# A change to a kernel

A Trainium2 kernel in raw Bass. Each change is traced through the code before it is run; then its result is given, and at the end why.

## The inputs

From the reference program:

~~~python
D_MODEL = 1024
BATCH = 1
SEQ = 256
DEPTH = 2
GRID_W = 64
CTX_LEN = 256
HEAD_DIM = 64
A_HEADS = 8
A_KV_HEADS = 2
A_WINDOW = 128
A_BLOCK = 128
B_HEADS = 8
NA_ROWS = 8
NA_COLS = 16
QA_W = A_HEADS * HEAD_DIM
KVA_W = A_KV_HEADS * HEAD_DIM
QKVB_W = B_HEADS * HEAD_DIM
EVEN_SPLITS = (QA_W, QA_W + KVA_W, QA_W + 2 * KVA_W, QA_W + 2 * KVA_W + QKVB_W, QA_W + 2 * KVA_W + 2 * QKVB_W)
EVEN_IN = QA_W + 2 * KVA_W + 3 * QKVB_W
EVEN_OUT = (A_HEADS + B_HEADS) * HEAD_DIM
C_HEADS = 16
C_Q_RANK = 384
C_KV_RANK = 256
C_NOPE = 64
C_ROPE = 32
C_V = 64
C_IN = C_Q_RANK + C_KV_RANK + C_ROPE
C_OUT = C_HEADS * C_V
Q_BLOCK = 128
D_FF = 4 * D_MODEL
N_EVEN = (DEPTH + 1) // 2
N_ODD = DEPTH // 2
ROPE_THETA = 10000.0
NORM_EPS = 1e-6
NEG_INF = -1e30
DEPTH_2 = 1
EPS = 1e-6
DN_HEADS = 4
DN_DK = 128
DN_DV = 128
DN_KEY = DN_HEADS * DN_DK
DN_VAL = DN_HEADS * DN_DV
DN_CONV = 3
CHUNK = 64
SC_WIDTH = 512
SC_CONV = 3
FN_GROUPS = 4
FN_GROUP_DIM = 128
N_BRANCH = 3
def setup_inputs(seed=0):
    out = dict(first_inputs(seed))
    for name, value in second_inputs(seed + 1).items():
        if name != "x":
            out[name + "_2"] = value
    return out
def setup_inputs(seed=0):
    import zlib
    import numpy as np
    out = dict(_drawn_inputs(seed))
    spreads = {}
    factors = {'norm_mix': 6.616,
     'a_q_norm': 8.0,
     'a_k_norm': 8.0,
     'a_sink': 8.0,
     'b_q_norm': 8.0,
     'b_k_norm': 8.0,
     'b_rpb': 8.0,
     'o_qa_norm': 8.0,
     'o_kva_norm': 6.375,
     'o_qn_nope': 8.0,
     'o_qn_rope': 8.0,
     'o_kn_nope': 8.0,
     'o_kn_rope': 8.0,
     'ctx_2': 52.552,
     'c_ctx_2': 64.0,
     'b_mod_2': 4.518,
     'norm1_g_2': 8.0,
     'dn_a_log_2': 3.57,
     'dn_dt_bias_2': 2.796,
     'dn_onorm_g_2': 200.0,
     'b_gate_2': 22.071,
     'norm2_g_2': 64.0,
     'final_g_2': 28.005,
     'w_fn_out_2': 5.574}
    for name, (base, spread) in spreads.items():
        noise = np.random.default_rng([zlib.crc32(name.encode()), seed]).standard_normal(out[name].shape)
        drawn = base * np.exp(spread * noise) if base else spread * noise
        out[name] = jnp.asarray(drawn.astype(out[name].dtype))
    for name, factor in factors.items():
        out[name] = (out[name] * factor).astype(out[name].dtype)
    return out
~~~

## The kernel

This version passes the check below. Parts that the changes do not touch are left out, as marked.

~~~python
from contextlib import ExitStack
import numpy as np
import concourse.bass as bass
from concourse import mybir
F32 = mybir.dt.float32
F32R = mybir.dt.float32r
ALU = mybir.AluOpType
ACT = mybir.ActivationFunctionType
AX = mybir.AxisListType
P = 128
D = 1024
DC = D // P
LAT = 256
TOK = 512
# ... lines 15 to 17 left out
GRID = 64
HD = 64
EVEN_HEADS = 16
MLA_HEADS = 16
MLA_QK = 96
# ... lines 23 to 26 left out
SIDES = 2
EPS = 1e-6
MASKED = -1e30
LEVELS = [1, 2, 4, 8, 16, 32, 64]
PART = 8
PARTS = 3
MAIN_BANKS = 5
# ... lines 34 to 39 stand in the diff
        out[name] = slice(at, at + n)
        at += n
    return out, at
PARAMS, N_PARAMS = columns(
    [("cond0", 16), ("cond2", 16), ("ada_b0", 96), ("ada_b1", 96), ("ada_b2", 96),
     ("norms0", 32), ("norms1", 32), ("norms2", 32),
     ("gain_even", 13), ("sink", 8),
     ("gain_cq", 3), ("gain_ckv", 2), ("gain_q96", 1), ("gain_kn", 1), ("gain_kr", 1),
# ... lines 48 to 55 stand in the diff
def rope_tables(dims):
    half = dims // 2
    quarter = half // 2
    inv = 10000.0 ** (-np.arange(quarter, dtype=np.float32) / quarter)
    t = np.arange(LAT)
    cos, sin = np.zeros((dims, LAT)), np.zeros((dims, LAT))
    swap = np.zeros((dims, dims))
    for part, pos in enumerate((t // GRID, t % GRID)):
        ang = pos[None, :].astype(np.float32) * inv[:, None].astype(np.float32)
        for second in range(2):
            rows = part * half + second * quarter + np.arange(quarter)
            cos[rows], sin[rows] = np.cos(ang), np.sin(ang)
        a = part * half + np.arange(quarter)
        swap[a, a + quarter] = -1.0
        swap[a + quarter, a] = 1.0
    return cos, sin, swap
def const_arrays():
    i, j = np.arange(P)[:, None], np.arange(P)[None, :]
    shared = np.zeros((P, N_SHARED), np.float32)
    shared[:, SHARED["ident"]] = i == j
    shared[:, SHARED["ones"]] = 1.0
# ... lines 77 to 83 stand in the diff
    scale = HD ** 0.5
    q, k = np.arange(LAT)[:, None], np.arange(LAT)[None, :]
    window = np.where(np.abs(q - k) <= 128, 0.0, MASKED * scale)
    first = np.clip(q % GRID - 8, 0, GRID - 16)
    near = np.where((k % GRID >= first) & (k % GRID < first + 16), 0.0, MASKED * scale)
# ... lines 89 to 98 stand in the diff
    rot = np.zeros((P, MLA_QK))
    rot[64:96, 64:96] = swap.T
    c1[:, C1["rot96"]] = rot
    c2 = np.zeros((P, N_C2), np.float32)
# ... lines 103 to 105 left out
    same = [i // s == j // s for s in LEVELS]
# ... lines 107 to 127 left out
def build(nc, dram, out):
    with ExitStack() as ctx:
# ... lines 130 to 132 left out
        def sem(name):
            if name not in sems:
                sems[name] = ctx.enter_context(nc.semaphore(name))
            return sems[name]
# ... lines 137 to 149 left out
        root = sb("root", 2, TOK)
# ... lines 151 to 159 left out
        eps = shared[:, SHARED["eps"]]
# ... lines 161 to 163 left out
        def k0(name):
            s = C0[name]
            return consts[:, c0_at + s.start:c0_at + s.stop]
        def k1(name):
            s = C1[name]
            return consts[:, c1_at + s.start:c1_at + s.stop]
# ... lines 170 to 185 left out
        qk = take(13, TOK)
        v0 = take(4, 640)
        near = take(8, 2 * LAT)
        prob = [take(TOK) for _ in range(6)]
# ... lines 190 to 192 left out
        q1 = take(MLA_HEADS, LAT)
# ... lines 194 to 196 left out
        ckv = take(2, TOK)
        krope = take(TOK)
        prob1 = [take(TOK) for _ in range(5)]
        probT1 = [take(TOK) for _ in range(4)]
# ... lines 201 to 220 left out
        for name, chunks, width in (("mlp0", 8, TOK), ("mlp1", 16, LAT), ("ffn", FF2 // P, LAT)):
            first = placed[0] + (0 if name == "ffn" else 3 * TOK)
# ... lines 223 to 258 left out
        Xb, VN, KD, BV, S = ([work[:, (2 * n + d) * 512:(2 * n + d + 1) * 512] for d in range(2)] for n in range(5))
# ... lines 260 to 272 left out
        def filled(eng, tag):
            b, _, n = groups[tag]
            eng.wait_ge(psum_filled[b], n + 1)
        def drained(eng, tag):
            b, n, _ = groups[tag]
            eng.wait_ge(psum_drained[b], n + 1)
        def bank(tag):
            return banks[groups[tag][0]]
        def free(tag):
            return psum_drained[groups[tag][0]]
        def columns512(a):
            return a.rearrange("p a b -> p (a b)").rearrange("p (k c) -> p k c", c=512)
        def even_units():
            units = []
            for c in range(8):
                for t in range(4):
                    for hf in range(2):
# ... lines 290 to 293 left out
                        if t >= 2:
                            bias = None
                        elif a:
                            bias = k0("window")[:, t * LAT:(t + 1) * LAT]
                        else:
                            bias = near[:, 2 * (c - 4) + hf, t * LAT:(t + 1) * LAT]
# ... lines 300 to 317 left out
        ATT = {
            "even": dict(units=even_units(), scale=HD ** -0.5, prob=prob, probT=probT, width=TOK, lag=4),
            "odd": dict(units=odd_units(), scale=MLA_QK ** -0.5, prob=prob1, probT=probT1, width=LAT, lag=4),
        }
        ADA_BATCHES = [(0, 0, 4), (0, 4, 12), (1, 0, 12), (2, 0, 5), (2, 5, 12)]
        ADA_ORDER = [(batch, n, blk) for batch, (n, lo, hi) in enumerate(ADA_BATCHES) for blk in range(lo, hi)]
        ADA_ENDS = [sum(hi - lo for _, lo, hi in ADA_BATCHES[:batch + 1]) for batch in range(len(ADA_BATCHES))]
        ADA_START, ADA_ATT = 4, 25
# ... lines 326 to 344 stand in the diff
                     [("even", c) for c in (0, 1, 2, 3, 12)]),
            "uq": ([q1[0:MLA_QK, i, :] for i in range(MLA_HEADS)], slice(0, MLA_QK), k1("rot96")[0:MLA_QK, :],
                   k1("cos96"), k1("sin96"), rtmp1, [("uq", i) for i in range(MLA_HEADS)]),
            "kr": ([krope[64:96, 0:LAT]], slice(64, 96), k1("rot96")[64:96, 64:96],
                   k1("cos96"), k1("sin96"), rtmp1, [("kr", 0)]),
# ... lines 350 to 355 left out
        def _(pe):
            mm = nc.tensor.matmul
            def open_group(tag, which=None):
                if which is None:
                    g = opened[0]
                    opened[0] += 1
                    b, n = g % MAIN_BANKS, g // MAIN_BANKS
                else:
                    b = SIDE_BANKS + which % 2
                    n = sum(1 for t in groups.values() if t[0] == b)
                groups[tag] = (b, n, n)
                if which is not None:
                    groups[tag] = (b, n, closed[which % 2])
                if n:
                    pe.wait_ge(psum_drained[b], n)
                return banks[b]
            def close(ins, tag):
                if groups[tag][0] >= SIDE_BANKS:
                    closed[groups[tag][0] - SIDE_BANKS] += 1
                ins.then_inc(psum_filled[groups[tag][0]], 1)
# ... lines 376 to 402 left out
            def split_linear(name, blocks, hi, lo, width, tag, before=None, lead=False):
# ... lines 404 to 413 left out
                for blk in blocks:
                    stream.append([name, blk, None])
                    first = m
# ... lines 417 to 452 left out
            def ada_block():
# ... lines 454 to 461 left out
                window = slice(ADA_WIDE - SIDES - row, 2 * ADA_WIDE - SIDES - row)
                for k in range(DC):
                    strip = slice(k % 4 * ADA_WIDE, (k % 4 + 1) * ADA_WIDE)
# ... lines 465 to 476 left out
            def norm(name, width, fill=True):
# ... lines 478 to 480 left out
                mm(b[:, 0:width], ones, sq_sum[:, 0:width], start=True, stop=False)
                if fill:
                    ada_block()
                pe.wait_ge(sem(f"{name}_sq"), DC)
                close(mm(b[:, 0:width], ones, sq[:, (DC - 1) % 2, 0:width], start=False, stop=True), t)
            def mean_of(name, i):
                it = ITEMS[name][i]
                pe.wait_ge(sem(f"{name}_sq"), i + 1)
                t = (name, "mean", i)
# ... lines 490 to 495 stand in the diff
                t = (name, "rot", i)
                b = open_group(t)
                close(mm(b[rows, 0:LAT], swap, acts[i], start=True, stop=True), t)
            def attention(name):
# ... lines 500 to 502 left out
                nprob, nprobT = len(a["prob"]), len(a["probT"])
                for p in range(n + lag + 1):
                    if p < n:
                        pair = [units[2 * p], units[2 * p + 1]]
# ... lines 507 to 570 left out
            items = ITEMS["even"]
            for blk in range(3):
                w = take_block("even_in", blk)
                for mi in range(4):
                    i = blk * 4 + mi
                    product(("even", i), DC, lambda k: w[:, k, mi * P:(mi + 1) * P], lambda k: h[:, k, :],
# ... lines 577 to 595 stand in the diff
            pe.wait_ge(sem("even_roped"), 5)
            pe.wait_ge(sem("near_ready"), 1)
            for t in range(4):
                drained(pe, ("va", t))
                drained(pe, ("vb", t))
            attention("even")
            linear("even_out", lambda k: h[:, k, :], TOK,
                   lambda k: drained(pe, ("even", "o", k)))
# ... lines 604 to 615 left out
            for name, n, width in (("cq", 3, LAT), ("ckv", 2, TOK)):
                t = (name, "ss")
                b = open_group(t, which=n)
                for i in range(n):
                    pe.wait_ge(sem(f"{name}_sq"), i + 1)
# ... lines 621 to 624 left out
            product(("kr", 0), DC, lambda k: w[:, k, P:P + 32], lambda k: h[:, k, :], rows=slice(64, 96))
            release_block(("kr", 0))
            mean_of("kr", 0)
            pe.wait_ge(sem("cq_scaled"), 3)
            for blk in range(2):
                w = take_block("uq", blk)
                for hi in range(8):
                    i = blk * 8 + hi
                    product(("uq", i), 3, lambda k: w[:, k, hi * MLA_QK:(hi + 1) * MLA_QK], lambda k: cq[:, k, :],
# ... lines 634 to 660 stand in the diff
            pe.wait_ge(sem("kr_copied"), MLA_HEADS)
            for i in range(8):
                drained(pe, ("uv", i))
            attention("odd")
# ... lines 665 to 736 left out
            for n in range(8):
# ... lines 738 to 741 left out
                if d == 0:
                    heads(("kk", t), lambda hd: kT[:, hd, t * P:(t + 1) * P], lambda hd: kT[:, hd, t * P:(t + 1) * P],
                          which=0)
# ... lines 745 to 837 left out
        def _(sp):
            def load(dst, src, s):
                sp.dma_start(dst, src).then_inc(sem(s), 16)
# ... lines 841 to 854 left out
        def _(act):
            A = nc.scalar.activation
            def load(dst, src, s):
                act.dma_start(dst, src).then_inc(sem(s), 16)
# ... lines 859 to 865 left out
            def norm(name, width, chunk_ready, shift, presplit=0):
                A(warm[:, :], eps, ACT.Sqrt)
                for c in range(DC):
# ... lines 869 to 873 left out
                    dst = sq[:, c % 2, 0:width] if c else sq_sum[:, 0:width]
                    A(dst, x[:, c, 0:width], ACT.Square).then_inc(sem(f"{name}_sq"), 1)
                t = (name, "ss")
                filled(act, t)
                A(root[:, 0, 0:width], bank(t)[:, 0:width], ACT.Sqrt, bias=eps, scale=1.0 / D).then_inc(free(t), 1)
                if shift is not None:
                    norm_shift(name, width, *shift)
            def norm_shift(name, width, n, at):
                for c in range(DC):
                    for s in range(width // LAT):
                        act.wait_ge(sem(f"{name}_m"), c * (width // LAT) + s + 1)
                        cols = slice(s * LAT, (s + 1) * LAT)
                        ins = A(h[:, c, cols], h[:, c, cols], ACT.Identity, bias=mod[n][:, at + c, s:s + 1])
                    ins.then_inc(sem(f"{name}_h"), 1)
            def ada_copy(batch):
                act.wait_ge(sem("ada_used"), ADA_ENDS[batch])
# ... lines 890 to 895 stand in the diff
                if i >= 2:
                    filled(act, (name, "mean", i - 2))
                A(sq[it["rows"], i % 2, 0:it["w"]], bank(it["tag"])[it["rows"], 0:it["w"]], ACT.Square)\
                    .then_inc(sem(f"{name}_sq"), 1)
            def item_root(name, i):
                it = ITEMS[name][i]
                t = (name, "mean", i)
                filled(act, t)
                if i >= 2:
                    drained(act, ITEMS[name][i - 2]["tag"])
                A(root[it["rows"], i % 2, 0:it["w"]], bank(t)[it["rows"], 0:it["w"]], ACT.Sqrt,
                  bias=eps[it["rows"], :]).then_inc(free(t), 1)
            def copy_out(tag, dst, width=TOK):
                filled(act, tag)
                A(dst, bank(tag)[:, 0:width], ACT.Copy).then_inc(free(tag), 1)
            split = [0]
            def split_until(end):
                while split[0] < end:
# ... lines 914 to 918 left out
                    A(split_part(w_hi, q), raw_part(q), ACT.Copy).then_inc(sem("w_hi_ready"), 1)
# ... lines 920 to 926 left out
            def mlp(name, width, func, end):
# ... lines 928 to 930 left out
                def high(f):
# ... lines 932 to 934 left out
                    A(HID[name][0][:, f % keep, :], relu[name][:, f % 3, 0:width], ACT.Copy).then_inc(sem(f"{name}_hidhi"), 1)
                for step, i in mlp_groups(name):
# ... lines 937 to 944 left out
                    ins.then_inc(free(tag) if name == "ffn" else sem(f"{name}_relu"), 1)
# ... lines 946 to 952 left out
            def attention(name):
# ... lines 954 to 957 left out
                for i in range(n + lag + 1):
                    if name == "even" and i % 2 == 0 and i // 2 - 1 in ada_ended:
                        ada_copy(ada_ended[i // 2 - 1])
                    if i < n:
# ... lines 962 to 966 left out
                        A(a["prob"][i % nprob][:, 0:u["n"]], bank(t)[:, 0:u["n"]], ACT.Exp, bias=stat[:, 1, i:i + 1],
                          scale=a["scale"], accum_out=stat[:, 2, i:i + 1]).then_inc(free(t), 1)
                        if u["sink"] is not None:
                            A(stat[:, 3, i:i + 1], par("sink")[:, u["sink"]:u["sink"] + 1], ACT.Exp,
                              bias=stat[:, 1, i:i + 1]).then_inc(sem("sink_exp"), 1)
                    if lag <= i < n + lag:
# ... lines 973 to 978 left out
                        A(a["probT"][j % nprobT][:, 0:w], bank(t)[:, 0:w], ACT.Copy).then_inc(free(t), 1)
            norm("mix0", TOK, lambda e, c: e.wait_ge(sem("x_in"), 16), None)
            ada_copy(0)
            load(consts[:, 0:N_C0], dram["c0"], "c0_in")
            norm_shift("mix0", TOK, 0, 0)
            for i in range(13):
                if i == 3:
# ... lines 986 to 998 stand in the diff
            norm("mlp0", TOK, lambda e, c: drained(e, ("even_out", c)), None, PARTS)
            split_norm("mlp0", TOK, 0, 24)
            mlp("mlp0", TOK, ACT.Relu, parts_before("mlp_down0"))
# ... lines 1002 to 1004 left out
            for name, n, width, rank in (("cq", 3, LAT, Q_RANK), ("ckv", 2, TOK, KV_RANK)):
                for i in range(n):
# ... lines 1007 to 1009 left out
                    if name == "ckv":
                        filled(act, ("cq", "ss"))
                    A(sq[:, i % 2, 0:width], bank((name, i))[:, 0:width], ACT.Square).then_inc(sem(f"{name}_sq"), 1)
            for at, (name, width, rank) in enumerate((("cq", LAT, Q_RANK), ("ckv", TOK, KV_RANK))):
                t = (name, "ss")
                filled(act, t)
                A(root[:, at, 0:width], bank(t)[:, 0:width], ACT.Sqrt, bias=eps, scale=1.0 / rank).then_inc(free(t), 1)
            item_square("kr", 0)
# ... lines 1018 to 1041 stand in the diff
            norm("mlp1", LAT, lambda e, c: drained(e, ("odd_out", c)), None, PARTS)
            split_norm("mlp1", LAT, 1, 24)
            mlp("mlp1", LAT, ACT.Relu, parts_before("mlp_down1"))
            def mix2_ready(e, c):
# ... lines 1046 to 1049 left out
            A(beta, gsum[:, :, 0:8], ACT.Sigmoid).then_inc(sem("gate_parts"), 1)
            A(dtmp[:, 1], dtmp[:, 1], ACT.Exp, scale=-1.0).then_inc(sem("act_chain"), 1)
            A(decay[:, 0:8], par("a_log"), ACT.Exp).then_inc(sem("gate_parts"), 1)
            act.wait_ge(sem("act_chain"), 1)
            A(dtmp[:, 2], dtmp[:, 1], ACT.Ln, bias=1.0).then_inc(sem("gate_parts"), 1)
            for i in range(12):
                name, dst, width = (("k", kT, TOK), ("v", vT, TOK), ("q", qT, LAT))[i // 4]
                act.wait_ge(sem("conv"), i + 1)
                A(dst[:, i % 4, 0:width], conv[:, i % 3, 0:width], ACT.Silu).then_inc(sem(f"{name}_silu"), 1)
            for i in range(4):
                filled(act, ("z", i))
                A(zs[:, i, :], bank(("z", i))[:, 0:LAT], ACT.Silu).then_inc(free(("z", i)), 1)
            for t in range(4):
                filled(act, ("vt", t))
                A(vtok[t], bank(("vt", t))[:, :].rearrange("p (a b) -> p a b", b=LAT), ACT.Copy).then_inc(free(("vt", t)), 1)
            for i in range(9):
                if i < 8:
# ... lines 1067 to 1071 left out
                    A(sq[:, i % 2, 0:width], src, ACT.Square).then_inc(sem("l2_sq"), 1)
                if i:
# ... lines 1074 to 1078 left out
                    A(root[:, j % 2, 0:width], bank(("l2", j))[:, 0:width], ACT.Sqrt, bias=eps)\
                        .then_inc(free(("l2", j)), 1)
# ... lines 1081 to 1085 left out
            A(eG, G, ACT.Exp).then_inc(sem("G_exp"), 1)
            A(eGL, tG, ACT.Exp).then_inc(sem("G_exp"), 1)
            A(eKD, dtmp[:, 0], ACT.Exp).then_inc(sem("G_exp"), 1)
# ... lines 1089 to 1095 left out
            for t in range(4):
                for d in range(2):
                    n = 2 * t + d
                    act.wait_ge(sem("zA"), n + 1)
                    for hd in range(DN_HEADS):
                        ins = A(zA[:, d, hd * P:(hd + 1) * P], zA[:, d, hd * P:(hd + 1) * P], ACT.Exp,
                                bias=G[:, t, 4 * d + hd:4 * d + hd + 1], scale=-1.0)
                    ins.then_inc(sem("decayA"), 1)
                    if t < 2:
                        act.wait_ge(sem("zB"), n + 1)
                        for hd in range(DN_HEADS):
                            ins = A(zB[:, d, hd * P:(hd + 1) * P], zB[:, d, hd * P:(hd + 1) * P], ACT.Exp,
                                    bias=nG[:, t, 4 * d + hd:4 * d + hd + 1])
# ... lines 1109 to 1129 left out
            for c in range(DC):
                A(gate_hi[:, c, :], h[:, c, 0:LAT], ACT.Copy).then_inc(sem("gate_in_hi"), 1)
            for i in range(24):
                split_until(min(parts_before("gate"), PART_END[("gate", i)] + PARTS))
                filled(act, ("gate", i))
                A(gates[:, i, :], bank(("gate", i))[:, 0:LAT], ACT.Sigmoid, bias=par("b_gate")[:, i:i + 1])\
                    .then_inc(free(("gate", i)), 1)
            for i in range(5):
                if i < 4:
# ... lines 1139 to 1141 left out
                    A(sq[:, i % 2, 0:LAT], onT[:, i, :], ACT.Square).then_inc(sem("on_sq"), 1)
                if i:
# ... lines 1144 to 1146 left out
                    A(root[:, (i - 1) % 2, 0:LAT], bank(("on", i - 1))[:, 0:LAT], ACT.Sqrt, bias=eps, scale=1.0 / P)\
                        .then_inc(free(("on", i - 1)), 1)
# ... lines 1149 to 1157 left out
        def _(dve):
            V = nc.vector
            count = [0]
            def link(ins):
                count[0] += 1
                ins.then_inc(sem("vector_chain"), 1)
                dve.wait_ge(sem("vector_chain"), count[0])
            def ada_bias(batch):
# ... lines 1166 to 1170 left out
                V.tensor_tensor(mod[n][:, at, :].rearrange("p (b m) s -> p b m s", m=4), got,
                                par(f"ada_b{n}").rearrange("p (b m s) -> p b m s", m=4, s=SIDES)[:, lo:hi, :, :], ALU.add)\
                    .then_inc(free(t), 1)
# ... lines 1174 to 1189 left out
            def residual(name, n, at, width, presplit=0):
                for c in range(DC):
# ... lines 1192 to 1194 left out
                    filled(dve, t)
                    for s in range(width // LAT):
                        cols = slice(s * LAT, (s + 1) * LAT)
                        ins = V.scalar_tensor_tensor(out=x[:, c, cols], in0=bank(t)[:, cols],
# ... lines 1199 to 1204 stand in the diff
                r = root[it["rows"], i % 2, 0:it["w"]]
                link(V.reciprocal(r, r))
                for n, (rows, gain, dst) in enumerate(it["outs"]):
                    ins = V.scalar_tensor_tensor(out=dst, in0=bank(it["tag"])[rows, 0:it["w"]], scalar=gain,
                                                 in1=root[rows, i % 2, 0:it["w"]], op0=ALU.mult, op1=ALU.mult)
                    ins.then_inc(sem(f"{name}_part"), 1)
                dve.wait_ge(sem(f"{name}_part"), (i + 1) * len(it["outs"]))
                V.engine_nop().then_inc(sem(f"{name}_scaled"), 1)
                V.engine_nop().then_inc(free(it["tag"]), 1)
            def rope(name, i):
                acts, rows, _, cos, sin, tmp, src = ROPE[name]
                t = (name, "rot", i)
                filled(dve, t)
                if i >= 2:
                    dve.wait_ge(sem(f"{name}_roped"), i - 1)
                V.tensor_tensor(tmp[rows, i % 2, :], bank(t)[rows, 0:LAT], sin[rows, :], ALU.mult)\
                    .then_inc(free(t), 1)
            def attention(name):
# ... lines 1223 to 1226 left out
                for i in range(n + lag + 2):
# ... lines 1228 to 1235 left out
                            ins = V.tensor_scalar(stat[:, 1, i:i + 1], stat[:, 0, i:i + 1], -a["scale"], None, ALU.mult)
                        else:
                            ins = V.tensor_scalar(stat[:, 1, i:i + 1], stat[:, 0, i:i + 1], -a["scale"],
                                                  nsink[:, u["sink"]:u["sink"] + 1], ALU.mult, ALU.min)
# ... lines 1240 to 1251 left out
                    if i >= lag + 2 and units[i - lag - 2]["last"]:
                        c = units[i - lag - 2]["c"]
                        dve.wait_ge(sem(f"{name}_pv"), i - lag - 1)
                        V.tensor_copy(h[:, c, 0:a["width"]], bank((name, "o", c))[:, 0:a["width"]])\
                            .then_inc(free((name, "o", c)), 1)
# ... lines 1257 to 1289 left out
            def mlp(name, width, end, n):
# ... lines 1291 to 1297 left out
                for step, i in mlp_groups(name):
                    if step == "up":
# ... lines 1300 to 1306 left out
                        V.tensor_tensor(relu[name][:, i % 3, 0:width], bank(tb)[:, 0:width], relu[name][:, i % 3, 0:width],
                                        ALU.mult).then_inc(free(tb), 1)
                        drained(dve, tb)
                        V.engine_nop().then_inc(sem(f"{name}_full"), 1)
# ... lines 1311 to 1314 left out
                    else:
# ... lines 1316 to 1323 left out
                        ins.then_inc(free(t), 1)
            nsink = stat[:, 3, 56:64]
            V.memset(cond[:, :, :, :], 0.0).then_inc(sem("cond_zero"), 1)
            dve.wait_ge(sem("consts_in"), 32)
            dve.wait_ge(sem("x_in"), 16)
            norm_root("mix0", TOK)
            ada_bias(0)
# ... lines 1331 to 1339 stand in the diff
                        ins = V.scalar_tensor_tensor(out=near[:, hd, :], in0=near[:, hd, :], scalar=HD ** 0.5,
                                                     in1=k0("near"), op0=ALU.mult, op1=ALU.add)
                    link(ins)
                    V.engine_nop().then_inc(sem("near_ready"), 1)
            for i in range(5):
                rope("even", i)
            attention("even")
# ... lines 1347 to 1354 left out
            for at, (name, n, width, dst) in enumerate((("cq", 3, LAT, cq), ("ckv", 2, TOK, ckv))):
                drained(dve, (name, "ss"))
                link(V.reciprocal(root[:, at, 0:width], root[:, at, 0:width]))
                for i in range(n):
                    t = (name, i)
                    link(V.scalar_tensor_tensor(out=dst[:, i, :], in0=bank(t)[:, 0:width],
                                                scalar=par(f"gain_{name}")[:, i:i + 1], in1=root[:, at, 0:width],
                                                op0=ALU.mult, op1=ALU.mult))
# ... lines 1363 to 1380 stand in the diff
            split_norm("mlp1", LAT, 1, 24)
            mlp("mlp1", LAT, parts_before("mlp_down1"), 1)
            ada_gains(2, 0)
# ... lines 1384 to 1387 left out
            for t in range(4):
                filled(dve, ("ba", t))
                V.tensor_copy(gsum[:, t, :], bank(("ba", t))[:, 0:16]).then_inc(free(("ba", t)), 1)
# ... lines 1391 to 1401 left out
            V.engine_nop().then_inc(sem("g_ready"), 1)
# ... lines 1403 to 1419 left out
            for i in range(12):
# ... lines 1421 to 1427 left out
                V.engine_nop().then_inc(sem("conv"), 1)
                V.engine_nop().then_inc(free(t), 1)
            sc_taps = par("conv_sc").rearrange("p (c t) -> p c t", t=3)
            def short_conv(i):
                filled(dve, ("sx", i))
                drained(dve, ("scc", i))
                V.tensor_tensor(sc_tmp[:, 0, :], bank(("sx", i))[:, 0:LAT], scx[:, i, :], ALU.mult)\
                    .then_inc(free(("sx", i)), 1)
# ... lines 1436 to 1438 left out
            def short_gate(i):
                drained(dve, ("sb", i))
                link(V.tensor_tensor(scx[:, i, :], scx[:, i, :], scb[:, i, :], ALU.mult))
                V.engine_nop().then_inc(sem("sc_ready"), 1)
# ... lines 1443 to 1450 left out
            for t in range(4):
                filled(dve, ("G", t))
                V.tensor_copy(gsum[:, t, :], bank(("G", t))[:, 0:16]).then_inc(free(("G", t)), 1)
# ... lines 1454 to 1458 left out
            V.engine_nop().then_inc(sem("G_parts"), 1)
# ... lines 1460 to 1467 left out
            def spread(m):
                return m.unsqueeze(1).to_broadcast([P, DN_HEADS, P])
            def masked_sums(n):
# ... lines 1471 to 1474 left out
                V.engine_nop().then_inc(sem("zA"), 1)
                if t < 2:
                    link(V.tensor_tensor(by_head(zB[:, d, :]), by_head(bank(tg)[:, :]), spread(k2(f"offT{d}")),
                                         ALU.subtract))
                    V.engine_nop().then_inc(sem("zB"), 1)
                V.engine_nop().then_inc(free(tg), 1)
            def decayed(n):
# ... lines 1482 to 1485 left out
                dst = Amat[:, t, :] if d == 0 else zC
# ... lines 1487 to 1491 left out
                if d:
                    V.engine_nop().then_inc(free(tk), 1)
                    V.tensor_tensor(Amat[:, t, :], Amat[:, t, :], zC, ALU.add).then_inc(sem("A_ready"), 1)
                    dve.wait_ge(sem("A_ready"), t + 1)
                if t < 2:
# ... lines 1497 to 1499 left out
                    if d:
                        V.engine_nop().then_inc(free(tq), 1)
# ... lines 1502 to 1508 left out
            def take_off(n):
                li, t = divmod(n, 4)
                filled(dve, ("tt", li, t))
                V.tensor_tensor(Y[:, t, :], Y[:, t, :], bank(("tt", li, t))[:, :], ALU.subtract)\
                    .then_inc(free(("tt", li, t)), 1)
# ... lines 1514 to 1538 left out
            for s in range(4):
                for d in range(2):
# ... lines 1541 to 1548 left out
                    dst = Xb[d] if s == 0 else BV[d]
# ... lines 1550 to 1553 left out
                    if s == 0:
                        V.engine_nop().then_inc(sem("X_ready"), 1)
                    if s < 3:
# ... lines 1557 to 1559 left out
                        V.engine_nop().then_inc(sem("KD_ready"), 1)
                if s:
                    for d in range(2):
# ... lines 1563 to 1569 left out
                        V.engine_nop().then_inc(free(("ks", d, s)), 1)
                        V.engine_nop().then_inc(sem("X_ready"), 1)
                for d in range(2):
                    t = SCAN[d][s]
                    if t < 2:
# ... lines 1575 to 1580 left out
                        V.engine_nop().then_inc(free(("o1", d, s)), 1)
                for d in range(2):
                    t = SCAN[d][s]
                    if s < 3:
# ... lines 1585 to 1587 left out
                                ins = V.tensor_copy(S[d][:, hs(hd)], bank(("S", d, s))[:, hs(hd)])
# ... lines 1589 to 1593 left out
                        V.engine_nop().then_inc(free(("S", d, s)), 1)
                    if t < 2:
                        filled(dve, ("o2", d, s))
                        link(V.tensor_tensor(otok[:, t, :], otok[:, t, :], bank(("o2", d, s))[:, :], ALU.add))
                        V.engine_nop().then_inc(free(("o2", d, s)), 1)
            V.engine_nop().then_inc(sem("o_ready"), 1)
            V.engine_nop().then_inc(sem("o_ready"), 1)
            ada_bias(4)
            for t in range(2):
                filled(dve, ("oT", t))
                V.tensor_copy(onT[:, :, t * P:(t + 1) * P], by_head(bank(("oT", t))[:, :])).then_inc(free(("oT", t)), 1)
# ... lines 1605 to 1616 left out
            for at, name in ((8, "sc_out"), (16, "fn_out"), (0, "dn_out")):
                for c in range(DC):
# ... lines 1619 to 1621 left out
                    V.tensor_tensor(gates[:, at + c, :], gates[:, at + c, :], bank(t)[:, 0:LAT], ALU.mult)\
                        .then_inc(free(t), 1)
# ... lines 1624 to 1636 left out
            for c in range(DC):
                V.scalar_tensor_tensor(out=h[:, c, 0:LAT], in0=x[:, c, 0:LAT], scalar=par("final_g")[:, c:c + 1],
                                       in1=root[:, 0, 0:LAT], op0=ALU.mult, op1=ALU.mult).then_inc(sem("result"), 1)
        @block.gpsimd
        def _(pool):
            def rope(name, i):
                acts, rows, _, cos, _, tmp, src = ROPE[name]
                t = (name, "rot", i)
                filled(pool, t)
                pool.wait_ge(sem(f"{name}_scaled"), src[i][1] + 1)
                nc.gpsimd.tensor_tensor(acts[i], acts[i], cos[rows, :], ALU.mult).then_inc(sem(f"{name}_cos"), 1)
                pool.wait_ge(sem(f"{name}_cos"), i + 1)
                drained(pool, t)
                nc.gpsimd.tensor_tensor(acts[i], acts[i], tmp[rows, i % 2, :], ALU.add)\
                    .then_inc(sem(f"{name}_roped"), 1)
                pool.wait_ge(sem(f"{name}_roped"), i + 1)
            def add_squares(name, width):
                for c in range(1, DC - 1):
                    pool.wait_ge(sem(f"{name}_sq"), c + 1)
                    if c > 1:
                        pool.wait_ge(sem(f"{name}_added"), c - 1)
                    nc.gpsimd.tensor_tensor(sq_sum[:, 0:width], sq_sum[:, 0:width], sq[:, c % 2, 0:width], ALU.add)\
                        .then_inc(sem(f"{name}_added"), 1)
            add_squares("mix0", TOK)
            for i in range(5):
# ... lines 1662 to 1671 stand in the diff
                nc.gpsimd.tensor_copy(k1h[64:96, hd, :], krope[64:96, :]).then_inc(sem("kr_copied"), 1)
            add_squares("mlp1", LAT)
            add_squares("mix2", TOK)
            drained(pool, ("vt", 3))
# ... lines 1676 to 1683 left out
            def spread(name, li):
# ... lines 1685 to 1715 left out
def kernel(**inputs):
# ... lines 1717 to 1726 left out
        return np.repeat(column(v), 2, axis=1)
# ... lines 1728 to 1734 left out
        return np.stack([column(u), column(v)], axis=2).reshape(P, -1)
# ... lines 1736 to 1783 left out
    near = a["b_rpb"][0][:, dr, dc].reshape(8, 2, P, LAT).transpose(2, 0, 1, 3).reshape(P, 8, 2 * LAT)
# ... lines 1785 to 1796 left out
~~~

## The check

Each version is built for the chip and then run in the instruction-level simulator with its race detector on. The run must end, and the outputs must be finite and agree with the reference within bounds. A version can fail by a data race, a semaphore race, a deadlock, NaN or inf, wrong values, a read of memory that it has not written, or a refusal by the build. The simulator fills memory that was never written with NaN and refuses most reads of bytes that still belong to an earlier tile.

## Change 1, to the kernel above

~~~diff
--- before.py
+++ after.py
@@ -34,6 +34,7 @@
 ADA_BANK = 5
 SIDE_BANKS = 6
 ADA_WIDE = 32
+STRIP = 32
 def columns(sizes):
     at, out = 0, {}
     for name, n in sizes:
@@ -48,8 +49,8 @@
      ("conv_qkv", 36), ("conv_sc", 12), ("a_log", 8), ("dt_bias", 8), ("onorm", 1),
      ("b_gate", 24), ("final_g", 8)])
 SHARED, N_SHARED = columns([("ident", P), ("ones", P), ("eps", 1), ("fold", ADA_WIDE)])
-C0, N_C0 = columns([("pair", P), ("rot", P), ("cos", LAT), ("sin", LAT), ("window", 2 * LAT), ("near", 2 * LAT)])
-C1, N_C1 = columns([("pair", P), ("mean96", MLA_QK), ("rot96", MLA_QK), ("cos96", LAT), ("sin96", LAT)])
+C0, N_C0 = columns([("avg", STRIP), ("spread", P), ("rot", P), ("cos", LAT), ("sin", LAT), ("window", 2 * LAT), ("near", 2 * LAT)])
+C1, N_C1 = columns([("avg", STRIP), ("spread", P), ("avg96", STRIP), ("spread96", MLA_QK), ("mean_kr", STRIP), ("rot96", MLA_QK), ("cos96", LAT), ("sin96", LAT)])
 C2, N_C2 = columns([("until0", P), ("until1", P), ("off0", P), ("off1", P), ("offT0", P), ("offT1", P),
                     ("between", P * len(LEVELS)), ("within", P * len(LEVELS)),
                     ("dft_tok", 4 * LAT), ("dft_cos", P), ("dft_nsin", P)])
@@ -77,7 +78,8 @@
     shared[:, SHARED["eps"]] = EPS
     shared[:, SHARED["fold"]] = np.tile(np.eye(ADA_WIDE), (P // ADA_WIDE, 1))
     c0 = np.zeros((P, N_C0), np.float32)
-    c0[:, C0["pair"]] = (i // HD == j // HD) / HD
+    strip, spread = np.arange(STRIP)[None, :], (i % STRIP == j // HD).astype(np.float32)
+    c0[:, C0["avg"]], c0[:, C0["spread"]] = (i // HD == strip) / HD, spread
     cos, sin, swap = rope_tables(HD)
     c0[:, C0["cos"]], c0[:, C0["sin"]] = np.tile(cos, (2, 1)), np.tile(sin, (2, 1))
     c0[:, C0["rot"]] = np.kron(np.eye(2), swap).T
@@ -89,10 +91,11 @@
     for name, m in (("window", window), ("near", near)):
         c0[:, C0[name]] = m.reshape(2, P, LAT).transpose(1, 0, 2).reshape(P, 2 * LAT)
     c1 = np.zeros((P, N_C1), np.float32)
-    c1[:, C1["pair"]] = (i // HD == j // HD) / HD
-    mean = np.zeros((P, MLA_QK))
-    mean[:64, :64], mean[64:96, 64:96] = 1 / 64, 1 / 32
-    c1[:, C1["mean96"]] = mean
+    c1[:, C1["avg"]], c1[:, C1["spread"]] = (i // HD == strip) / HD, spread
+    mean = np.zeros((P, STRIP))
+    mean[:64, 0], mean[64:96, 1] = 1 / 64, 1 / 32
+    c1[:, C1["avg96"]], c1[:, C1["spread96"]] = mean, spread[:, :MLA_QK]
+    c1[:, C1["mean_kr"]] = 1 / 32
     cos, sin, swap = rope_tables(32)
     c1[:64, C1["cos96"]] = 1.0
     c1[64:96, C1["cos96"]], c1[64:96, C1["sin96"]] = cos, sin
@@ -326,19 +329,24 @@
         ada_steps = [5 * j // 4 for j in range(ADA_ATT)]
         ada_ended = {ada_steps[ADA_ENDS[batch] - ADA_START - 1]: batch for batch in (1, 2, 3)}
         def even_items():
-            return [dict(tag=("even", i), rows=slice(0, P), w=TOK, mat=k0("pair"), scale=1.0,
+            return [dict(tag=("even", i), rows=slice(0, P), w=TOK, avg=k0("avg"), spread=k0("spread"), share=1,
+                         squares=prob, raw=qk[:, i, :],
                          outs=[(slice(0, P), par("gain_even")[:, i:i + 1], qk[:, i, :])]) for i in range(13)]
         def q_items():
-            return [dict(tag=("uq", i), rows=slice(0, MLA_QK), w=LAT, mat=k1("mean96")[0:MLA_QK, :], scale=1.0,
+            return [dict(tag=("uq", i), rows=slice(0, MLA_QK), w=LAT, avg=k1("avg96")[0:MLA_QK, :], spread=k1("spread96"),
+                         share=2, squares=prob1, raw=q1[0:MLA_QK, i, :],
                          outs=[(slice(0, MLA_QK), par("gain_q96")[0:MLA_QK, :], q1[0:MLA_QK, i, :])])
                     for i in range(MLA_HEADS)]
         def k_items():
-            return [dict(tag=("uk", i), rows=slice(0, P), w=TOK, mat=k1("pair"), scale=1.0,
+            raws = probT1 + prob1[4:]
+            return [dict(tag=("uk", i), rows=slice(0, P), w=TOK, avg=k1("avg"), spread=k1("spread"), share=1,
+                         squares=prob1, raw=raws[i % RAWS],
                          outs=[(slice(hf * HD, hf * HD + HD), par("gain_kn")[hf * HD:hf * HD + HD, :],
                                 k1h[0:HD, 2 * i + hf, :]) for hf in range(2)]) for i in range(8)]
         def kr_items():
-            return [dict(tag=("kr", 0), rows=slice(64, 96), w=TOK, mat=k1("mean96")[64:96, 64:96], scale=1.0,
+            return [dict(tag=("kr", 0), rows=slice(64, 96), w=TOK, mat=k1("mean_kr")[64:96, :],
                          outs=[(slice(64, 96), par("gain_kr")[64:96, :], krope[64:96, :])])]
+        RAWS = 5
         ITEMS = {"even": even_items(), "uq": q_items(), "uk": k_items(), "kr": kr_items()}
         ROPE = {
             "even": ([qk[:, c, 0:LAT] for c in (0, 1, 2, 3, 12)], slice(0, P), k0("rot"), k0("cos"), k0("sin"), rtmp,
@@ -490,6 +498,26 @@
                 b = open_group(t, which=i)
                 close(mm(b[it["rows"], 0:it["w"]], it["mat"], sq[it["rows"], i % 2, 0:it["w"]],
                          start=True, stop=True), t)
+            def means_of(name, g):
+                items = ITEMS[name][4 * g:4 * g + 4]
+                t = (name, "mean", g)
+                b = open_group(t, which=g)
+                for j, it in enumerate(items):
+                    pe.wait_ge(sem(f"{name}_sq"), 4 * g + j + 1)
+                    ins = mm(b[j * STRIP:(j + 1) * STRIP, 0:it["w"]], it["avg"], it["squares"][j][it["rows"], 0:it["w"]],
+                             start=True, stop=True)
+                close(ins, t)
+            def spread_of(name, g, first=0, count=4):
+                pe.wait_ge(sem(f"{name}_inverse"), g + 1)
+                for i in range(4 * g + first, min(4 * g + first + count, len(ITEMS[name]))):
+                    it, strip = ITEMS[name][i], slice(i % 4 * STRIP, (i % 4 + 1) * STRIP)
+                    t = (name, "spread", i // it["share"])
+                    at = i % it["share"] * it["w"]
+                    b = open_group(t) if at == 0 else bank(t)
+                    ins = mm(b[it["rows"], at:at + it["w"]], it["spread"][strip, :], root[strip, g % 2, 0:it["w"]],
+                             start=True, stop=True)
+                    if i % it["share"] == it["share"] - 1:
+                        close(ins, t)
             def rope(name, i):
                 acts, rows, swap, _, _, _, src = ROPE[name]
                 pe.wait_ge(sem(f"{name}_scaled"), src[i][1] + 1)
@@ -577,19 +605,25 @@
                             before=h_ready("mix0") if i == 0 else None)
                     if mi == 3:
                         release_block(("even", i))
-                    if i:
-                        mean_of("even", i - 1)
+                    if i and i % 4 == 0:
+                        means_of("even", i // 4 - 1)
+                    if i % 4 == 1 and i > 4:
+                        spread_of("even", i // 4 - 1)
             w = take_block("even_in_a", 0)
             product(("even", 12), DC, lambda k: w[:, k, 0:P], lambda k: h[:, k, :])
-            mean_of("even", 11)
+            means_of("even", 2)
             for t in range(4):
                 product(("va", t), DC, lambda k: h[:, k, t * P:(t + 1) * P], lambda k: w[:, k, P:2 * P], width=P)
                 if t == 1:
-                    mean_of("even", 12)
+                    means_of("even", 3)
+                if t == 3:
+                    spread_of("even", 2)
             release_block(("va", 3))
             w = take_block("even_in", 3)
             for t in range(4):
                 product(("vb", t), DC, lambda k: h[:, k, t * P:(t + 1) * P], lambda k: w[:, k, :])
+                if t == 0:
+                    spread_of("even", 3)
                 rope("even", t)
             release_block(("vb", 3))
             rope("even", 4)
@@ -634,27 +668,36 @@
                             rows=slice(0, MLA_QK), width=LAT)
                     if hi == 7:
                         release_block(("uq", i))
-                    if i:
-                        mean_of("uq", i - 1)
-                    if i >= 3:
-                        rope("uq", i - 3)
-            mean_of("uq", 15)
+                    if i and i % 4 == 0:
+                        means_of("uq", i // 4 - 1)
+                    if i >= 7 and i % 4 == 3:
+                        spread_of("uq", i // 4 - 1)
+                    if i >= 8:
+                        rope("uq", i - 8)
             rope("kr", 0)
             w = take_block("ukv", 0)
             pe.wait_ge(sem("ckv_scaled"), 2)
             for i in range(8):
                 product(("uk", i), 2, lambda k: w[:, k, i * P:(i + 1) * P], lambda k: ckv[:, k, :])
-                if i < 3:
-                    rope("uq", 13 + i)
-                if i:
-                    mean_of("uk", i - 1)
+                if i == 0:
+                    means_of("uq", 3)
+                if i == 2:
+                    spread_of("uq", 3)
+                if i == 4:
+                    means_of("uk", 0)
+                if i >= 6:
+                    spread_of("uk", 0, 2 * (i - 6), 2)
+                rope("uq", 8 + i)
             release_block(("uk", 7))
-            mean_of("uk", 7)
             w = take_block("ukv", 1)
             for t in range(4):
                 for half in range(2):
                     product(("uv", 2 * t + half), 2, lambda k: ckv[:, k, t * P:(t + 1) * P],
                             lambda k: w[:, k, half * 512:(half + 1) * 512])
+                if t == 0:
+                    means_of("uk", 1)
+                if t >= 2:
+                    spread_of("uk", 1, 2 * (t - 2), 2)
             release_block(("uv", 7))
             pe.wait_ge(sem("uq_roped"), MLA_HEADS)
             pe.wait_ge(sem("uk_scaled"), 8)
@@ -890,6 +933,24 @@
                 if batch:
                     filled(act, ("adaT", batch - 1))
                 A(ada_row, banks[ADA_BANK][:, :], ACT.Copy).then_inc(sem("ada_copied"), 1)
+            def group_root(name, g):
+                t = (name, "mean", g)
+                items = ITEMS[name][4 * g:4 * g + 4]
+                rows, w = slice(0, len(items) * STRIP), items[0]["w"]
+                filled(act, t)
+                if g >= 2:
+                    filled(act, (name, "spread", (4 * g - 5) // items[0]["share"]))
+                A(root[rows, g % 2, 0:w], bank(t)[rows, 0:w], ACT.Sqrt, bias=eps[rows, :]).then_inc(free(t), 1)
+            def item_raw(name, i):
+                it = ITEMS[name][i]
+                if i % 4 == 0 and i:
+                    group_root(name, i // 4 - 1)
+                filled(act, it["tag"])
+                A(it["squares"][i % 4][it["rows"], 0:it["w"]], bank(it["tag"])[it["rows"], 0:it["w"]], ACT.Square)\
+                    .then_inc(sem(f"{name}_sq"), 1)
+                if name == "uk" and i >= RAWS:
+                    act.wait_ge(sem("uk_scaled"), i - RAWS + 1)
+                A(it["raw"], bank(it["tag"])[it["rows"], 0:it["w"]], ACT.Copy).then_inc(free(it["tag"]), 1)
             def item_square(name, i):
                 it = ITEMS[name][i]
                 filled(act, it["tag"])
@@ -986,13 +1047,11 @@
                     load(near[:, :, :], dram["near"], "near_in")
                 if i == 6:
                     load(consts[:, N_C0:N_C0 + N_C1], dram["c1"], "c1_in")
-                item_square("even", i)
-                if i:
-                    item_root("even", i - 1)
+                item_raw("even", i)
             for t in range(4):
                 copy_out(("va", t), v0[:, t, 512:640], P)
                 if t == 1:
-                    item_root("even", 12)
+                    group_root("even", 3)
             for t in range(4):
                 copy_out(("vb", t), v0[:, t, 0:512])
             attention("even")
@@ -1018,24 +1077,20 @@
             drained(act, ("cq", 2))
             item_root("kr", 0)
             filled(act, ("kr", "mean", 0))
+            drained(act, ("kr", 0))
+            drained(act, ("ckv", 1))
             for i in range(16):
-                item_square("uq", i)
-                if i == 1:
-                    drained(act, ("kr", 0))
-                    drained(act, ("ckv", 1))
-                if i:
-                    item_root("uq", i - 1)
-            item_root("uq", 15)
+                item_raw("uq", i)
             for i in range(8):
                 if i == 0:
-                    filled(act, ("uq", "mean", 15))
-                item_square("uk", i)
-                if i == 1:
-                    drained(act, ("uq", 15))
-                if i:
-                    item_root("uk", i - 1)
-            item_root("uk", 7)
+                    group_root("uq", 3)
+                    drained(act, ("uq", "spread", 5))
+                if i == 4:
+                    filled(act, ("uq", "spread", 7))
+                item_raw("uk", i)
             for i in range(8):
+                if i == 2:
+                    group_root("uk", 1)
                 copy_out(("uv", i), v1[:, i // 2, (i % 2) * 512:(i % 2 + 1) * 512])
             attention("odd")
             act.dma_start(consts[:, 0:N_C2], dram["c2"]).then_inc(sem("c2_in"), 16)
@@ -1199,6 +1254,27 @@
                                                      scalar=mod[n][:, at + c, s:s + 1], in1=x[:, c, cols],
                                                      op0=ALU.mult, op1=ALU.add)
                     ins.then_inc(free(t), 1)
+            def group_inverse(name, g):
+                items = ITEMS[name][4 * g:4 * g + 4]
+                rows = slice(0, len(items) * STRIP)
+                drained(dve, (name, "mean", g))
+                V.reciprocal(root[rows, g % 2, 0:items[0]["w"]], root[rows, g % 2, 0:items[0]["w"]])\
+                    .then_inc(sem(f"{name}_inverse"), 1)
+            def group_scale(name, g, first=0, count=4):
+                for i in range(4 * g + first, min(4 * g + first + count, len(ITEMS[name]))):
+                    it = ITEMS[name][i]
+                    t = (name, "spread", i // it["share"])
+                    at = i % it["share"] * it["w"]
+                    filled(dve, t)
+                    drained(dve, it["tag"])
+                    for rows, gain, dst in it["outs"]:
+                        V.scalar_tensor_tensor(out=dst, in0=it["raw"][rows, :], scalar=gain,
+                                               in1=bank(t)[rows, at:at + it["w"]], op0=ALU.mult, op1=ALU.mult)\
+                            .then_inc(sem(f"{name}_part"), 1)
+                    dve.wait_ge(sem(f"{name}_part"), (i + 1) * len(it["outs"]))
+                    V.engine_nop().then_inc(sem(f"{name}_scaled"), 1)
+                    if i % it["share"] == it["share"] - 1:
+                        V.engine_nop().then_inc(free(t), 1)
             def item_scale(name, i):
                 it = ITEMS[name][i]
                 drained(dve, (name, "mean", i))
@@ -1331,9 +1407,10 @@
             ada_gains(0, 0)
             norm_scale("mix0", TOK, 0, 0)
             link(V.tensor_scalar(nsink, par("sink"), -1.0, None, ALU.mult))
-            for i in range(13):
-                item_scale("even", i)
-                if i == 9:
+            for g in range(4):
+                group_inverse("even", g)
+                group_scale("even", g)
+                if g == 1:
                     dve.wait_ge(sem("c0_in"), 16)
                     dve.wait_ge(sem("near_in"), 16)
                     for hd in range(8):
@@ -1363,18 +1440,22 @@
                     V.engine_nop().then_inc(free(t), 1)
                     V.engine_nop().then_inc(sem(f"{name}_scaled"), 1)
             item_scale("kr", 0)
-            for i in range(16):
-                item_scale("uq", i)
-                if i >= 3:
-                    rope("uq", i - 3)
-            dve.wait_ge(sem("uq_roped"), 13)
-            rope("kr", 0)
-            for i in range(8):
-                if i == 1:
-                    dve.wait_ge(sem("kr_roped"), 1)
-                if i < 3:
-                    rope("uq", 13 + i)
-                item_scale("uk", i)
+            group_inverse("uq", 0)
+            for g in range(4):
+                group_scale("uq", g)
+                if g < 3:
+                    group_inverse("uq", g + 1)
+                if g == 2:
+                    rope("kr", 0)
+                if g < 3:
+                    for i in range(4 * g, 4 * g + 4):
+                        rope("uq", i)
+            for g in range(2):
+                group_inverse("uk", g)
+                if g == 0:
+                    for i in range(12, 16):
+                        rope("uq", i)
+                group_scale("uk", g)
             attention("odd")
             residual("odd_out", 1, 16, LAT, PARTS)
             ada_gains(1, 1)
@@ -1662,10 +1743,10 @@
                 rope("even", i)
             add_squares("mlp0", TOK)
             add_squares("mix1", TOK)
-            for i in range(13):
+            for i in range(8):
                 rope("uq", i)
             rope("kr", 0)
-            for i in range(13, 16):
+            for i in range(8, 16):
                 rope("uq", i)
             pool.wait_ge(sem("kr_roped"), 1)
             for hd in range(MLA_HEADS):
~~~

### Trace

1. Hunks in order.
- Constants: `STRIP = 32`. `pair`/`mean96` become `avg` [128,32], `spread`, `avg96`, `spread96` and `mean_kr`.
- `ITEMS`: items gain `squares` (prob or prob1), `raw` (qk, q1, or five tiles `probT1 + prob1[4:]`) and `share` (1, or 2 for uq). `RAWS = 5`.
- PE: `means_of` puts four items' means in one side bank. `spread_of` opens main banks and reads `root`. The even, uq, uk and uv schedules are reordered.
- ACT: `group_root` and `item_raw`, the latter draining the product bank by a copy. `item_raw` adds a wait on `uk_scaled`.
- DVE: `group_inverse` and `group_scale`. The ropes move to new places.
- Pool: the kr rope moves to after eight uq ropes.

2. Constants. `spread = (i % STRIP == j // HD)` makes row 0 of each strip feed columns 0-63 and row 1 feed 64-127. `avg` has zero columns from 2 on, so those mean rows are 0, their root is sqrt(eps), and their reciprocal is finite. The 32 partitions read by `root[strip, g % 2, ...]` are therefore all written for each item present. `avg96` rows 0-63 give 1/64 in column 0 and rows 64-95 give 1/32 in column 1, matching `spread96`.

3. Are the squares overwritten before PE reads them? Even item 4 reuses prob[0]. `item_raw` first calls `group_root(name, 0)`, whose `filled(act, t)` follows all four mean matmuls. Closed by that line. The last even group has one item, so rows 0:32 are both written and read.

4. Root slots. `group_root` with g=2 writes slot 0 and waits for spread (8-5)//share: 3 for even, 1 for uq, each the last reader of group 0. With g=3 the wait is for 7 or 3. At the uq-to-uk seam, `drained(act, ("uq", "spread", 5))` covers slot 0, and `filled(act, ("uq", "spread", 7))` covers slot 1 before uk's second root. For kr and ckv, `drained(act, ("kr", 0))` and `drained(act, ("ckv", 1))` precede the first uq root.

5. Even order on the five main banks. The groups run e0..e5, s0..s3, e6..e9, s4..s7, e10..e12, va0..va3, s8..s11, vb0, s12, rot0. Each waits for the group five places back. s0 needs e1 (an ACT copy), e7 needs s0 (scaled by DVE group 0), e11 needs s4, s8 needs e12, and s12 needs s8. ACT reaches e12 after `group_root(2)`, which needs mean 2, issued by PE right after product 12. DVE's later groups meet only earlier PE work. No cycle appears here.

6. Do two uq spreads share a bank safely? With `share=2`, items 0 and 1 use strips 0:32 and 32:64, different row tiles, and write columns 0:256 and 256:512 of one bank with nothing between. The Trainium skill's PSUM page warns that different row tiles must not access one bank at once, and that doing so collides. `start=True` on the second matmul clears only bits, and nothing accumulates there, so the values stand if the writes do not overlap. Whether the simulator overlaps two PE matmuls is not shown. This stays a possible fault.

7. Uq order on PE after `u7`: S0, S1, u8, r0, u9, r1, u10, r2, u11, S2, S3, r3, u12, r4, u13, r5, u14, r6, u15, S4, S5, r7, then kr. S4 needs u13 drained by ACT. r8 needs S4, which DVE drains in `group_scale("uq", 2)`. DVE then runs `group_inverse` 3, kr and ropes 8-11. S6 needs k0 and S7 needs r8, so all of these progress.

8. Uk on PE, from the `for i in range(8)` loop. Trip 4 is product k4, mean 0 in a side bank, then rope 12. Trip 5 is k5, rope 13. Trip 6 is k6, `spread_of("uk", 0, 0, 2)` (sk0 and sk1, `share=1`), rope 14. Trip 7 is k7, sk2, sk3, rope 15. Number the main groups with k5 = g: r13 = g+1, k6 = g+2, sk0 = g+3, sk1 = g+4, r14 = g+5. By `b, n = g % MAIN_BANKS, g // MAIN_BANKS` with `MAIN_BANKS = 5`, r14 lands on k5's bank. `pe.wait_ge(psum_drained[b], n)` then holds rope 14 until k5 is drained. The body of `product` is left out; its calls pass no side-bank choice.

9. Who drains k5? Only ACT's `item_raw("uk", 5)`, in its last line, `A(it["raw"], ...).then_inc(free(it["tag"]), 1)`. Just before it stands `if name == "uk" and i >= RAWS: act.wait_ge(sem("uk_scaled"), i - RAWS + 1)`, which is `uk_scaled >= 1` for i=5. Items 0 to 4 pass without that wait, so ACT arrives here and stops.

10. Who raises `uk_scaled`? Only `group_scale` for uk, and group 0 comes first, through `sem(f"{name}_scaled")`; the cq, ckv and kr increments use other names. Could DVE reach it first? DVE runs `group_inverse("uk", 0)`, then `for i in range(12, 16): rope("uq", i)`, and only then `group_scale(name, g)`. DVE's rope 14 begins with `filled(dve, t)` for ("uq", "rot", 14).

11. Can an earlier release break the chain? The other groups between do advance: k6 needs r11, sk0 needs k4, and sk1 needs r12, all released. PE therefore fills sk0 and sk1 and arrives at rope 14. sk0's data is ready, but DVE is in-order and sits at rope 14. Hence PE r14 waits for ACT's k5 copy, ACT waits for `uk_scaled` from DVE, and DVE waits for PE r14. All three waits stand in fixed program order, so no timing avoids the cycle.

12. Remaining places, briefly. The raw tiles avoid the squares, since `raws` takes prob1[4] and the squares use prob1[0..3]. Attention's overwrites of probT1 come after PE's wait on `uk_scaled` 8. In the Pool order, kr's rope stands after eight uq ropes, matching DVE's kr rope after ropes 0-7. The dtype declaration of `root`, a matmul operand here, is left out.

13. Ranking. The row-tile sharing of step 6 would come earlier in the run, but it is only possible. The three-engine cycle of steps 8-11 is met on every schedule, at k5 in the odd layer. The forecast is a hang.

Verdict before the run: it deadlocks (chance of passing: 4 in 100).

### Result

The version failed with a data race.

~~~text
PsumBankConflict: PSUM bank conflict (core 0): PE WRITE(bank0) and the earlier PE WRITE(bank0) both use PSUM bank 0, partitions 0-31, and nothing orders them: the earlier instruction is PE instruction #2632 and engine PE is only synchronized with PE instructions through #2622. PSUM collision: two Tensor Engine matmuls from different row tiles (stationary operands at SBUF partitions 0 and 32, tiling mode 32x128) write the same PSUM bank quadrant (partitions 0-95 and 0-95) without ordering. The PE array runs different row tiles of one tiling mode concurrently; on trn2 this is NRT error 1004 (PSUM_COLLISION) at 4 or more fp32 columns per matmul and silently wrong sums at 1-2 columns.
Prior Instruction I-3388 :  PE Matmult wait:S[psum_drained0]>=52 out=[dt.float32@bank0_set:[[512, 96], [1, 256]]] in=[dt.float32@root_set:[[1024, 32], [1, 256]], dt.float32@consts_set+2016:[[3840, 32], [1, 96]]] start_tensor_calc=True stop_tensor_calc=True tile_size=(32, 128) tile_position=(0, 0) 
Current Instruction I-3389 :  PE Matmult out=[dt.float32@bank0_set+256:[[512, 96], [1, 256]]] in=[dt.float32@root_set+32768:[[1024, 32], [1, 256]], dt.float32@consts_set+124896:[[3840, 32], [1, 96]]] start_tensor_calc=True stop_tensor_calc=True tile_size=(32, 128) tile_position=(32, 0)  update:S[psum_filled0]++1
~~~

## Trying a fix

Step 6 named this: I-3388 and I-3389 are one uq pair in bank0, row tiles 0 and 32, unordered since #2622. A completion wait between them keeps `share=2`. Steps 8-11's cycle needs DVE reordered; the dropped `uq_roped` and `kr_roped` waits, guarding `rtmp1` slot 0, must return.

~~~diff
--- before.py
+++ after.py
@@ -515,8 +515,12 @@
                     at = i % it["share"] * it["w"]
                     b = open_group(t) if at == 0 else bank(t)
+                    if at:
+                        pe.wait_ge(sem(f"{name}_half"), i // it["share"] + 1)
                     ins = mm(b[it["rows"], at:at + it["w"]], it["spread"][strip, :], root[strip, g % 2, 0:it["w"]],
                              start=True, stop=True)
                     if i % it["share"] == it["share"] - 1:
                         close(ins, t)
+                    else:
+                        ins.then_inc(sem(f"{name}_half"), 1)
             def rope(name, i):
                 acts, rows, swap, _, _, _, src = ROPE[name]
@@ -1447,14 +1451,18 @@
                     group_inverse("uq", g + 1)
                 if g == 2:
+                    dve.wait_ge(sem("uq_roped"), 7)
                     rope("kr", 0)
+                    dve.wait_ge(sem("kr_roped"), 1)
                 if g < 3:
                     for i in range(4 * g, 4 * g + 4):
                         rope("uq", i)
-            for g in range(2):
-                group_inverse("uk", g)
-                if g == 0:
-                    for i in range(12, 16):
-                        rope("uq", i)
-                group_scale("uk", g)
+            group_inverse("uk", 0)
+            for i in range(12, 14):
+                rope("uq", i)
+            for half in range(2):
+                group_scale("uk", 0, 2 * half, 2)
+                rope("uq", 14 + half)
+            group_inverse("uk", 1)
+            group_scale("uk", 1)
             attention("odd")
             residual("odd_out", 1, 16, LAT, PARTS)
~~~

The first matmul of each uq pair now completes before the second starts. DVE scales uk items 0 and 1 before rope 14, releasing ACT's k5 copy, and items 2 and 3 before rope 15, matching PE. Around the kr rope, slot 0 is guarded on both sides against Pool. One semaphore is added. Tracing the five banks finds no cycle; races through left-out memory aliases remain the main risk. Chance of passing: 77 in 100.

The patched version passed the check.

The run confirms that the patch's three changes, printed in two hunks, pass together; it was not run on a chip. None was tested alone, so the DVE reorder and the two restored waits are not proven separately. The `uq_half` wait cures the conflict by real order and keeps `share=2`, giving up the overlap of a pair's two matmuls. The claim of no bank cycle rested on the left-out body of `product`.

## Why change 1 failed

The deciding rule is in the message and on the Trainium skill's PSUM page: different row tiles of one tiling mode may not write one bank × quadrant unordered, and disjoint columns do not help. Before the change, `mean_of` opened a bank for each item and closed it after one matmul, so `psum_drained` stood before the next use of that bank.

The failing form would fail on a chip too: the page reports error 1004 at 4 or more fp32 columns per matmul, and these write 256.

The trace in hindsight. Step 6 named the pair and the rule, then closed with "This stays a possible fault". It assumed the outcome depended on whether the simulator overlaps two matmuls. The race detector needs only the absence of an order, and queue order does not separate row tiles. The conflict was certain.

Step 13 then ranked it below the hang as "only possible", while conceding that it comes earlier in the run.

The cycle of steps 8-11 recounts correctly, but the failing run stopped before it. Its count, too, rests on the left-out body of `product`, and no run shows it.

Step 12 compared the order of the kr rope on Pool and DVE, but not the waits that the change removed. DVE's rope kr writes `rtmp1` slot 0, and no wait held it until Pool's uq rope 6 had read that slot; uq rope 8 had the same gap behind kr. Matching order on two engines is not an order between them.

To carry over. When a change packs several matmuls into one PSUM bank, compare the start partitions of their stationary operands: different row tiles of one tiling mode that write the same bank and quadrant need an order between them beyond queue order, even at disjoint columns. Once no such order is found, rank the fault as certain.
